# A change to a kernel

A Trainium2 kernel in raw Bass for eight cores. Each change is traced through the code before it is run; then its result is given, and at the end why.

## The inputs

From the reference program:

~~~python
D_MODEL = 1024
BATCH = 4
SEQ = 8192
DEPTH = 1
CHUNK = 64
MIX_WIDTH = D_MODEL
CONV_WIDTH = D_MODEL // 2
CONV_HEADS = 8
CONV_K = 31
GMLP_WIDTH = D_MODEL // 2
GMLP_HEADS = 8
GMLP_HEAD_DIM = GMLP_WIDTH // GMLP_HEADS
GMLP_CHUNK = 2 * CHUNK
IN_WIDTH = 2 * CONV_WIDTH + 2 * GMLP_WIDTH
D_FF = 2816
FFN_CONV_K = 3
NORM_EPS = 1e-6
LN_EPS = 1e-5
kernel_name = "hybrid_conformer_gmlp_convffn_block"
def setup_inputs(seed: int = 0) -> dict:
    key = jax.random.key(seed)
    ks = jax.random.split(key, 24)
    f32 = jnp.float32
    nrm = lambda k, s, scale: jax.random.normal(k, s, f32) * scale
    L = DEPTH
    return {
        "x": jax.random.normal(ks[0], (BATCH, SEQ, D_MODEL), f32),
        "mix_norm_g": 1.0 + nrm(ks[1], (L, D_MODEL), 0.02),
        "w_in": nrm(ks[2], (L, D_MODEL, IN_WIDTH), D_MODEL ** -0.5),
        "b_in": nrm(ks[3], (L, IN_WIDTH), 0.02),
        "conv_a_w": nrm(ks[4], (L, CONV_K, CONV_WIDTH), CONV_K ** -0.5),
        "conv_a_b": nrm(ks[5], (L, CONV_WIDTH), 0.02),
        "ln_a_g": 1.0 + nrm(ks[6], (L, CONV_WIDTH), 0.02),
        "ln_a_b": nrm(ks[7], (L, CONV_WIDTH), 0.02),
        "ln_b_g": 1.0 + nrm(ks[8], (L, GMLP_WIDTH), 0.02),
        "ln_b_b": nrm(ks[9], (L, GMLP_WIDTH), 0.02),
        "w_spatial": nrm(ks[10], (L, GMLP_HEADS, GMLP_CHUNK, GMLP_CHUNK), GMLP_CHUNK ** -0.5),
        "b_spatial": 1.0 + nrm(ks[11], (L, GMLP_HEADS, GMLP_CHUNK), 0.02),
        "w_out": nrm(ks[12], (L, MIX_WIDTH, D_MODEL), MIX_WIDTH ** -0.5),
        "ffn_norm_g": 1.0 + nrm(ks[13], (L, D_MODEL), 0.02),
        "w_up": nrm(ks[14], (L, D_MODEL, 2 * D_FF), D_MODEL ** -0.5),
        "conv_f_w": nrm(ks[15], (L, FFN_CONV_K, 2 * D_FF), FFN_CONV_K ** -0.5),
        "conv_f_b": nrm(ks[16], (L, 2 * D_FF), 0.02),
        "w_down": nrm(ks[17], (L, D_FF, D_MODEL), D_FF ** -0.5),
        "final_norm_g": 1.0 + nrm(ks[18], (D_MODEL,), 0.02),
    }
~~~

## The kernel

This version passes the check below. Parts that the changes do not touch are left out, as marked.

~~~python
import numpy as np
from contextlib import ExitStack
import concourse.bass as bass
import concourse.mybir as mybir
from concourse.bass_utils import run_bass_kernel_spmd
F32 = mybir.dt.float32
BF16 = mybir.dt.bfloat16
AF = mybir.ActivationFunctionType
ALU = mybir.AluOpType
NCORES = 8
D = 1024
SEQ = 8192
TOK = 4096
HALO = 128
TT = 512
NT = TOK // TT
DFF = 2816
NFC = DFF // 128
KD = D // 128
RMS_EPS = 1e-6
LN_EPS = 1e-5
NSLOT = 4
NSET = 3
SLOT_EL = 4096
NUNIT = 23
C_G1, C_G2, C_G3 = 0, 8, 16
C_BIN = 24
C_CB = 36
C_LAG = 40
C_LAB = 44
C_CFW = 48
C_CFB = 180
C_HM = 224
# ... lines 34 to 39 left out
EDGES = ((0, 8), (8, 16), (16, 22))
IN_COLS = {0: 512, 1: 0, 2: 1024, 3: 1536}
DN_GROUPS = ((0, 8), (8, 8), (16, 6))
G_COL = {"g1": C_G1, "g2": C_G2, "g3": C_G3}
K_MASK, K_TAPS, K_IDENT, K_TAPSF, NK = 0, 128, 256, 288, 412
def tile_len(ti):
    return HALO if ti == 0 else TT
def tile_col(ti):
# ... lines 48 to 57 stand in the diff
    return 1 - ti if ti < 2 else ti
def norm_order(which, ti):
    return [("sq", which, ti), ("stat", which, ti), ("y", which, ti, 0), ("y", which, ti, 1)]
# ... lines 61 to 77 stand in the diff
    for ti in range(1, NT + 1):
        between = {}
        def put(slot, *stages):
# ... lines 81 to 91 stand in the diff
            put(1, n3[1], n3[2])
            put(2, n3[3])
            for i in range(4):
                put(3 + i, ("store", ti - 1, (2 * i, 2 * i + 1)))
            if far <= NT:
                for i, stage in enumerate(load_x(far)):
                    put(7 + i, stage)
# ... lines 99 to 101 left out
        if nxt <= NT:
# ... lines 103 to 109 left out
            n2 = norm_order("g2", nxt)
            if far <= NT:
                n1 = norm_order("g1", far)
# ... lines 113 to 123 left out
        for slot, stage in enumerate(units):
# ... lines 125 to 132 left out
def unit_of(stage):
    if stage[0] in ("in", "out"):
        return stage[2]
    if stage[0] == "invv":
        return 3
    if stage[0] == "up":
        return 6 + stage[2]
    if stage[0] == "dn":
        return 17 + stage[2] * 3 + stage[3]
    return None
def bank_plan(order):
    count = [0] * 8
    plan = {}
    idle = list(range(8))
    def take(label, hold=False):
        b = idle.pop(0)
        if not hold:
            idle.append(b)
        count[b] += 1
        plan[label] = (b, count[b])
    def release(label):
        idle.append(plan[label][0])
    for stage in order:
        kind = stage[0]
# ... lines 157 to 172 left out
        elif kind == "st2":
            take(("mean", stage[1]), hold=True)
            take(("msq", stage[1]), hold=True)
        elif kind == "lna":
            release(("mean", stage[1]))
            release(("msq", stage[1]))
        elif kind == "out":
            for e in range(4):
                take(("out", stage[1], (stage[2] - 4) * 4 + e))
        elif kind == "up":
# ... lines 183 to 190 stand in the diff
                for i in range(4):
                    take(("dn", ti, sw * 4 + i), hold=True)
            if gi == 2:
                for i in range(4):
                    release(("dn", ti, sw * 4 + i))
    return plan
def last_group(stage):
    if stage[0] == "in":
        return stage + (3,)
    if stage[0] == "invv":
        return stage + (tile_len(stage[1]) // 128 - 1,)
# ... lines 202 to 208 stand in the diff
    dt = nc.dram_tensor
    xs_d = dt("xs", [128, KD * (HALO + TOK)], F32, kind="ExternalInput").ap()
    w_all = dt("w_all", [NUNIT, 128, SLOT_EL], F32, kind="ExternalInput").ap()
    vecs_d = dt("vecs", [128, NV], F32, kind="ExternalInput").ap()
    tiles_d = dt("tiles", [128, 512], F32, kind="ExternalInput").ap()
    cvt_d = dt("cvt", [128, 4, 512], F32, kind="ExternalInput").ap()
    small_d = dt("small", [128, NK], F32, kind="ExternalInput").ap()
    outT = dt("outT", [D, TOK], F32, kind="ExternalOutput").ap()
    scr = dt("scr", [NUNIT, 128, SLOT_EL + 64], BF16, kind="Internal").ap()
    outT_v = outT.rearrange("(k p) t -> p k t", p=128)
# ... lines 219 to 237 stand in the diff
        if casts:
            cast_total[slot] += 16
            fills.append(("cast", cast_total[slot]))
        else:
            load_total[slot] += 16
            fills.append(("load", load_total[slot]))
        if keeps[n]:
            keep_total[slot] += 16
# ... lines 246 to 248 left out
    with ExitStack() as es:
        sem = lambda name: es.enter_context(nc.semaphore(name))
# ... lines 251 to 253 left out
        w_cast = [sem(f"w_cast{i}") for i in range(NSLOT)]
        w_full = [sem(f"w_full{i}") for i in range(NSLOT)]
        w_kept = [sem(f"w_kept{i}") for i in range(NSLOT)]
        o_done = [sem(f"o_done{k}") for k in range(KD)]
        full = [sem(f"ps_full{b}") for b in range(8)]
        free = [sem(f"ps_free{b}") for b in range(8)]
        p_zero = sem("p_zero")
        d_zero = sem("d_zero")
        d_const = sem("d_const")
        d_wsm = sem("d_wsm")
        d_lbb = sem("d_lbb")
# ... lines 265 to 270 stand in the diff
        a_gv = sem("a_gv")
        d_bn = sem("d_bn")
        a_rsb = sem("a_rsb")
        d_vln = sem("d_vln")
        d_sgu = sem("d_sgu")
        d_cev = sem("d_cev")
# ... lines 277 to 289 left out
        sb = lambda name, shape, dtp: es.enter_context(nc.sbuf_tensor(name, shape, dtp))
        ring = [sb(f"ring{i}", [128, SLOT_EL], BF16) for i in range(NSLOT)]
# ... lines 292 to 294 left out
        mx = sb("mx", [128, KD, TT], BF16)
        a = sb("a", [128, 4 * (31 + TT)], BF16)
        a_i = a[:].rearrange("p (t c) -> p t c", c=4)
        a_p = a[:].rearrange("p (c t) -> p c t", c=4)
        ash = sb("ash", [128, 16 * (TT + 28)], BF16)
        ash_i = ash[:].rearrange("p (j t c) -> p j t c", j=4, c=4)
        ash_p = ash[:].rearrange("p (j c t) -> p j c t", j=4, c=4)
        cu = sb("cu", [128, 4, TT], F32)
        vt = sb("vt", [128, 4, 512], F32)
        vln = sb("vln", [128, 4, 512], BF16)
# ... lines 305 to 311 left out
        acc = [[sb(f"acc{i}{j}", [128, TT], F32) for j in range(2)] for i in range(NSET)]
        hist = sb("hist", [128, NFC, 2, 2 + 4 * NT], F32)
        bbuf = [sb(f"bb{i}", [128, TT], F32) for i in range(2)]
        ed = [sb(f"ed{i}", [128, NFC, 2, 2], F32) for i in range(2)]
        bsp = sb("bsp", [128, 4, 128], F32)
        yh = sb("yh", [128, KD, 2], BF16)
        yc_h = sb("yc_h", [128, KD, 2], BF16)
        diag = sb("diag", [128, 128, 32], BF16)
        small = acc[0][0]
# ... lines 321 to 324 left out
        wsm = sb("wsm", [128, 8, 128], BF16)
        tiles = sb("tiles_s", [128, 512], F32)
        vecs = sb("vecs_s", [128, NV], F32)
        onesm = sb("onesm", [128, 128], BF16)
# ... lines 329 to 331 left out
        rsb = sb("rsb", [128, 4], F32)
        psb = [es.enter_context(nc.psum_tensor(f"ps{i}", [128, 512], F32)) for i in range(8)]
        xh = xbuf[0][:, 0:2, :].rearrange("p a (k t) -> p (a k) t", t=HALO)
        sq2 = g[:, 0:8, :]
        y1_h = g[:, 8:10, :].rearrange("p a (k t) -> p (a k) t", t=HALO)
        mx_h = g[:, 10:12, :].rearrange("p a (k t) -> p (a k) t", t=HALO)
# ... lines 338 to 344 stand in the diff
        hc_t = acc[2][1][:, 128:376].rearrange("p (i c t) -> p i c t", i=2, c=4)
# ... lines 346 to 352 stand in the diff
        block = es.enter_context(nc.Block())
        vcol = lambda c: vecs[:, c:c + 1]
        bank = lambda label: psb[plan[label][0]]
        full_of = lambda label: (full[plan[label][0]], plan[label][1])
# ... lines 357 to 363 stand in the diff
        vt_no = lambda ti: {1: 0, 0: 4}[ti] if ti < 2 else 5 + (ti - 2) * 4
        def x_of(which, ti, k):
            if ti == 0:
                return xh[:, k, HALO - norm_len(which, ti):HALO]
            return xbuf[ti % NX][:, k, :]
        def sq_of(which, ti, k):
            if ti == 0:
                return mx_h[:, k, :] if which == "g1" else y1_h[:, k, 0:2]
            return sq2[:, k, :] if (which, ti) == ("g1", 2) else mx[:, k, :]
        rstd_of = lambda which, ti: st_r_h[:, 0:norm_len(which, ti)] if ti == 0 else st_r[:]
        y1_of = lambda ti: y1_h if ti == 0 else y1
        cu_of = lambda ti: cu_h if ti == 0 else cu
        vt_of = lambda ti: vt_h if ti == 0 else vt
        vln_of = lambda ti: vln_h if ti == 0 else vln
# ... lines 378 to 383 left out
        def unit_read(n):
            s = uses[n]
            if s[0] != "dn":
                return full_of(last_group(s))
            if s[3] == 2:
                return full_of(("dn", s[1], s[2] * 4 + 3))
            return (dn_read, 4 * (s[1] - 1) + 2 * s[2] + s[3] + 1)
        dn_read = sem("dn_read")
        @block.tensor
        def _(pe):
            def group(label, pairs, out, ready=()):
                b, n = plan[label]
                if n > 1:
                    pe.wait_ge(free[b], n - 1)
                for i, (lhsT, rhs) in enumerate(pairs):
                    if i < len(ready):
                        pe.wait_ge(*ready[i])
                    mm = pe.matmul(out, lhsT, rhs, start=(i == 0), stop=(i == len(pairs) - 1))
                mm.then_inc(full[b], 1)
            for stage in order:
                kind = stage[0]
# ... lines 405 to 411 stand in the diff
                    b, use = plan[stage]
                    if use > 1:
                        pe.wait_ge(free[b], use - 1)
                    for ch in range(4):
                        for hh in range(2):
                            for i in range(2):
                                mm = pe.matmul(psb[b][64 * hh:64 * hh + 64, ch * 128:(ch + 1) * 128],
                                               lbb[i][:, ch * 128 + hh * 64:ch * 128 + hh * 64 + 64],
                                               wsm[:, 2 * ch + hh, :], start=i == 0, stop=i == 1)
                    mm.then_inc(full[b], 1)
                elif kind == "stat":
                    _, which, ti = stage
                    T = norm_len(which, ti)
                    m = norm_no[which, ti]
                    if m == 0:
                        pe.wait_ge(d_const, 2)
                    group(stage, [(onesm[:], sq_of(which, ti, k)) for k in range(KD)], bank(stage)[:, 0:T],
# ... lines 429 to 440 stand in the diff
                    for s in range(tile_len(ti) // 128):
                        group(stage + (s,), [(y1_of(ti)[:, k, s * 128:(s + 1) * 128], w[:, k, :]) for k in range(KD)], bank(stage + (s,))[:, :])
                elif kind == "sp":
                    _, ti, ch = stage
                    nsub = tile_len(ti) // 128
                    pe.wait_ge(d_vln, vt_no(ti) + nsub)
# ... lines 447 to 464 stand in the diff
                    taken = lambda j, c0: ash_i[:, j, c0:c0 + T, ch] if interleaved(ti) else ash_p[:, j, ch, c0:c0 + T]
                    for q in range(8):
                        for j in range(4):
                            mm = pe.matmul(psb[b][32 * j:32 * j + 32, 0:T], diag[:, (4 * ch + j) * 8 + q, :],
                                           taken(j, 4 * q), start=q == 0, stop=q == 7, tile_position=(0, 32 * j))
                    mm.then_inc(full[b], 1)
                elif kind == "st2":
                    ti = stage[1]
                    T = late_len(ti)
                    sums = [("mean", ti), ("msq", ti)]
                    for ch in range(4):
# ... lines 476 to 479 left out
                        for i, label in enumerate(sums):
                            b, use = plan[label]
                            if ch == 0 and use > 1:
                                pe.wait_ge(free[b], use - 1)
                            mm = pe.matmul(psb[b][:, 0:T], ones5[:], yc_of(ti)[:, 4 * i + ch, :], start=ch == 0, stop=ch == 3)
                            if ch == 3:
                                mm.then_inc(full[b], 1)
                elif kind == "out":
                    _, ti, u = stage
                    T = late_len(ti)
# ... lines 490 to 495 left out
                elif kind == "up":
                    _, ti, j = stage
                    w = slot_w(n)
                    for pr in range(2):
                        jj = 2 * j + pr
                        wg = lambda k: w[:, k, 2 * pr * 128:(2 * pr + 1) * 128]
                        wv = lambda k: w[:, k, (2 * pr + 1) * 128:(2 * pr + 2) * 128]
# ... lines 503 to 522 stand in the diff
                    for i in range(4):
                        b, use = plan[("dn", ti, sw * 4 + i)]
                        if gi == 0 and use > 1:
                            pe.wait_ge(free[b], use - 1)
                        for c in range(cnt):
                            mm = pe.matmul(psb[b][:, :], rv[:, c, i * 128:(i + 1) * 128], g[:, f0 + c, :],
                                           start=f0 + c == 0, stop=f0 + c == NFC - 1)
                        if gi == 2 and i < 3:
                            mm.then_inc(full[b], 1)
                    if gi < 2:
                        mm.then_inc(dn_read, 1)
                    else:
                        mm.then_inc(full[b], 1)
        @block.scalar
        def _(act):
            def gate_tail(ti, jj):
# ... lines 539 to 544 stand in the diff
                    _, which, ti = stage
                    m = norm_no[which, ti]
                    if m > 0:
                        before = [x for x in norm_no if norm_no[x] == m - 1][0]
                        act.wait_ge(*full_of(("stat",) + before))
                    if which == "g1":
                        if ti > 2:
                            act.wait_ge(*full_of(("out", ti - 1, 7)))
# ... lines 553 to 562 left out
                elif kind == "y" and stage[3] == 0:
                    _, which, ti, _ = stage
                    T = norm_len(which, ti)
# ... lines 566 to 570 left out
                    elif ti > 0:
                        act.wait_ge(d_y, m * KD)
                    act.wait_ge(*full_of(label))
                    act.activation(out=rstd, in_=bank(label)[:, 0:T], func=AF.Ln, bias=vcol(C_EPSR),
                                   scale=1.0).then_inc(rsem(label), 1)
                    act.wait_ge(*free_of(label))
# ... lines 577 to 592 stand in the diff
                    for s in range(tile_len(ti) // 128):
                        act.wait_ge(*free_of(stage + (s,)))
                        act.activation(out=vt_of(ti)[:, s, :], in_=vt_of(ti)[:, s, :], func=AF.Gelu).then_inc(a_gv, 1)
                elif kind == "vln":
                    ti = stage[1]
                    nsub = tile_len(ti) // 128
                    act.wait_ge(d_bn, 2 * (vt_no(ti) + nsub))
                    _, var, rs = bn_of(ti)
                    if ti > 1:
                        act.wait_ge(d_vln, vt_no(ti))
                    act.activation(out=rs[:, 0:nsub], in_=var[:, 0:nsub, 1], func=AF.Ln, bias=vcol(C_EPSL),
                                   scale=1.0).then_inc(a_rsb, 1)
                    act.wait_ge(a_rsb, 2 * turn(ti) + 1)
                    act.activation(out=rs[:, 0:nsub], in_=rs[:, 0:nsub], func=AF.Exp, scale=-0.5).then_inc(a_rsb, 1)
                elif kind == "conv":
                    _, ti, ch = stage
                    T = tile_len(ti)
# ... lines 610 to 617 stand in the diff
                    act.activation(out=yc_of(ti)[:, 4 + ch, :], in_=src, func=AF.Square, bias=vcol(C_CB + ch),
                                   scale=1.0).then_inc(rsem(stage), 1)
                elif kind == "lna":
                    ti = stage[1]
                    _, var, rs = ln_of(ti)
                    act.wait_ge(*free_of(("msq", ti)))
# ... lines 624 to 627 left out
                    act.activation(out=rs, in_=rs, func=AF.Exp, scale=-0.5).then_inc(a_ra, 1)
                    for ch in range(4):
                        act.wait_ge(d_lna, 8 * turn(ti) + 2 * ch + 2)
                        act.activation(out=mix_of(ti, ch), in_=cc_of(ti, ch), func=AF.Silu, bias=vcol(C_LAB + ch),
                                       scale=vcol(C_LAG + ch)).then_inc(a_silu, 1)
                elif kind == "up":
                    _, ti, j = stage
                    for jj in (2 * j, 2 * j + 1):
# ... lines 636 to 645 stand in the diff
                        if no >= NSET:
                            act.wait_ge(p_g, no - NSET + 1)
                        act.activation(out=ag[:, 2:TT], in_=bank(gate)[:, 2:TT], func=AF.Identity,
                                       bias=vcol(C_CFB + jj), scale=vcol(C_CFW + 88 + jj))
                        act.activation(out=bbuf[jj % 2][:, 2:TT], in_=bank(gate)[:, 1:TT - 1], func=AF.Identity, bias=0.0,
                                       scale=vcol(C_CFW + 44 + jj)).then_inc(a_up, 1)
                        act.wait_ge(*full_of(val))
                        act.activation(out=av[:, 2:TT], in_=bank(val)[:, 2:TT], func=AF.Identity,
                                       bias=vcol(C_CFB + NFC + jj), scale=vcol(C_CFW + 88 + NFC + jj)).then_inc(a_up, 1)
                        if jj > 0:
# ... lines 656 to 661 stand in the diff
                    act.wait_ge(p_edge, 18 * (ti - 1) + 6 * grp + 6)
                    act.activation(out=ed[1][:, f0:f1, 0, :], in_=ed[0][:, f0:f1, 0, :], func=AF.Silu).then_inc(a_edge, 1)
        @block.vector
        def _(dve):
            dve.memset(onesm[:], 1.0 / D).then_inc(d_const, 1)
            dve.memset(ones5[:], 1.0 / 512).then_inc(d_const, 1)
            for stage in order:
# ... lines 669 to 683 left out
                elif kind == "y":
# ... lines 685 to 687 left out
                    for k in range(4 * half, 4 * half + 4):
                        src = x_of(which, ti, k)
                        if which == "g3":
                            dst = src
                            dve.wait_ge(*free_of(("dn", ti, k)))
                        elif which == "g1":
                            dst = y1_of(ti)[:, k, :]
                        else:
                            dst = yh[:, k, :] if ti == 0 else y[:, k, :]
                            dve.wait_ge(*free_of(("out", ti, k)))
                        dve.scalar_tensor_tensor(out=dst, in0=src, scalar=vcol(G_COL[which] + k), in1=rstd_of(which, ti),
                                                 op0=ALU.mult, op1=ALU.mult).then_inc(d_y, 1)
# ... lines 700 to 713 stand in the diff
                    sums, var, _ = bn_of(ti)
                    if ti == 1:
                        dve.wait_ge(*free_of(("bsp",)))
                    nsub = tile_len(ti) // 128
                    for s in range(nsub + 1):
                        if s < nsub:
                            label = stage + (s,)
                            dve.wait_ge(*full_of(label))
# ... lines 722 to 728 left out
                elif kind == "vln":
# ... lines 730 to 732 left out
                    for s in range(tile_len(ti) // 128):
                        dve.tensor_scalar(out=vln_of(ti)[:, s, :], in0=vt_of(ti)[:, s, :], scalar1=var[:, s, 0:1], scalar2=rs[:, s:s + 1],
                                          op0=ALU.subtract, op1=ALU.mult).then_inc(d_vln, 1)
                elif kind == "sp":
# ... lines 737 to 742 stand in the diff
                    if ch == 0:
# ... lines 744 to 757 stand in the diff
                        dve.wait_ge(*free_of(("in", 0, 1, e)))
                    dve.tensor_scalar(out=a_i[:, 0:30, :], in0=a_h[:, HALO - 30:HALO, :], scalar1=vcol(C_HM),
# ... lines 760 to 766 stand in the diff
                        dve.memset(a_p[:, 0:3, 30 + TT], 0.0).then_inc(d_zero, 1)
                    dve.tensor_copy(out=new, in_=old).then_inc(d_cev, 1)
                elif kind == "hconv":
                    for i in range(2):
                        dve.tensor_tensor(out=hc_t[:, i, :, :], in0=a_h[:, HALO - 32 + i:HALO - 1 + i, :].rearrange("p t c -> p c t"),
                                          in1=taps_f, op=ALU.mult).then_inc(d_hconv, 1)
                    dve.wait_ge(d_hconv, 2)
                    dve.tensor_reduce(out=hc_s, in_=hc_t, op=ALU.add, axis=mybir.AxisListType.X).then_inc(d_hconv, 1)
# ... lines 775 to 780 left out
                elif kind == "lna":
                    ti = stage[1]
                    T = late_len(ti)
# ... lines 784 to 829 left out
                elif kind == "dn" and stage[3] == 2:
                    _, ti, sw, _ = stage
                    for dc in range(sw * 4, sw * 4 + 4):
# ... lines 833 to 836 left out
                        dve.tensor_tensor(out=dst, in0=dst, in1=bank(label)[:, :], op=ALU.add).then_inc(rsem(label), 1)
        @block.gpsimd
        def _(pool):
            def gate_mul(ti, jj):
                ag, av = acc[set_of(ti, jj)]
                pool.wait_ge(a_gate, up_no(ti, jj) + 1)
                pool.wait_ge(*free_of(("val", ti, jj)))
                if jj == 0 and ti > 1:
# ... lines 845 to 867 stand in the diff
                        ag = acc[set_of(ti, jj)][0]
                        pool.wait_ge(*free_of(("gate", ti, jj)))
                        pool.tensor_tensor(out=ag[:, 2:TT], in0=ag[:, 2:TT], in1=bbuf[jj % 2][:, 2:TT], op=ALU.add).then_inc(p_add, 1)
                        if jj > 0:
# ... lines 872 to 874 left out
                elif kind == "edge":
                    _, ti, grp = stage
                    f0, f1 = EDGES[grp]
                    h0 = 4 * (ti - 1)
                    e0 = 18 * (ti - 1) + 6 * grp
                    spread = lambda c: (vecs[:, c:c + 44].rearrange("p (v j) -> p j v", v=2)[:, f0:f1, :]
                                        .unsqueeze(3).to_broadcast([128, f1 - f0, 2, 2]))
                    raw = lambda tap: hist[:, f0:f1, :, h0 + tap:h0 + tap + 2]
# ... lines 883 to 889 stand in the diff
                            pool.wait_ge(p_edge, e0 + 3)
                        pool.tensor_tensor(out=e_term, in0=raw(tap), in1=spread(C_CFW + 44 * tap), op=ALU.mult).then_inc(p_edge, 1)
                        pool.wait_ge(p_edge, e0 + 2 * tap)
                        pool.tensor_tensor(out=e_sum, in0=e_sum, in1=e_term, op=ALU.add).then_inc(p_edge, 1)
                    pool.wait_ge(p_edge, e0 + 5)
                    pool.tensor_tensor(out=e_sum, in0=e_sum, in1=spread(C_CFB), op=ALU.add).then_inc(p_edge, 1)
                elif kind == "edgemul":
                    _, ti, grp = stage
                    f0, f1 = EDGES[grp]
                    no = 3 * (ti - 1) + grp + 1
                    pool.wait_ge(p_edge, 6 * no)
                    pool.wait_ge(a_edge, no)
                    pool.tensor_tensor(out=g[:, f0:f1, 0:2], in0=ed[1][:, f0:f1, 0, :], in1=ed[0][:, f0:f1, 1, :],
                                      op=ALU.mult).then_inc(p_edgemul, 1)
        @block.sync
# ... lines 905 to 928 stand in the diff
                    loaded += 1
                if kind == "keep":
                    for n in range(NSLOT):
                        keep(n)
                if kind == "shift":
                    ti = stage[1]
                    T = tile_len(ti)
                    sp.wait_ge(d_cev, ti)
                    if ti == 1:
                        sp.wait_ge(p_zero, 1)
                    else:
                        sp.wait_ge(*full_of(("conv", ti - 1, 3)))
                    if interleaved(ti - 1) and not interleaved(ti):
                        sp.wait_ge(d_zero, 1)
                    for e in range(4):
# ... lines 944 to 949 stand in the diff
                                dst, src = ash_p[32 * r:32 * r + 32, j, :, :], a_p[32 * j:32 * j + 32, :, r:r + T + 28]
                            sp.dma_start(out=dst, in_=src).then_inc(s_shift, 16)
                elif kind == "lx":
                    _, ti, part = stage
                    T = tile_len(ti)
                    k = 2 * part
# ... lines 956 to 961 stand in the diff
                        sp.wait_ge(o_done[k], 16 * (ti - NX))
                        sp.wait_ge(o_done[k + 1], 16 * (ti - NX))
                    kn = 2 if ti else KD
# ... lines 965 to 971 stand in the diff
                    _, ti, ks = stage
                    oc = (ti - 1) * TT
                    for k in ks:
                        sp.wait_ge(d_y, norm_no["g3", ti] * KD + k + 1)
                        sp.dma_start(out=outT_v[:, k, oc:oc + TT], in_=xbuf[ti % NX][:, k, :]).then_inc(o_done[k], 16)
            for k in range(KD):
                sp.wait_ge(o_done[k], 16 * NT)
# ... lines 979 to 982 left out
    for u, c0 in IN_COLS.items():
# ... lines 984 to 1023 left out
    small = np.empty((128, NK), np.float32)
# ... lines 1025 to 1032 left out
        t0 = half * TOK
# ... lines 1034 to 1055 left out
~~~

## The check

Each version is built for the chip and then run in the instruction-level simulator with its race detector on. The run must end, and the outputs must be finite and agree with the reference within bounds. A version can fail by a data race, a semaphore race, a deadlock, NaN or inf, wrong values, a read of memory that it has not written, or a refusal by the build. The simulator fills memory that was never written with NaN and refuses most reads of bytes that still belong to an earlier tile. The race detector takes semaphore waits and drains, with what follows from them, as order. Queue order serves between TensorE's matmuls and transposes, except in the row-tile case below; on another engine it does not order a compute instruction's write after an earlier compute instruction's read, whatever the distance. It also counts as data races, when nothing orders them, two engines on one PSUM bank and 32-partition quadrant, reads included; two matmuls from different row tiles of one tiling mode into one bank and quadrant; and two Pool instructions in which different Q7 cores both read or both write the same 16 partitions, the cores being counted from each operand's start partition. A wait on an engine's compute instruction covers its earlier compute instructions. Most reads of SBUF or PSUM bytes last written under another tensor's name are refused, padding included.

## Change 1, to the kernel above

~~~diff
--- before.py
+++ after.py
@@ -48,10 +48,12 @@
     return 0 if ti == 0 else HALO + (ti - 1) * TT
 def late_len(ti):
     return 2 if ti == 0 else TT
+def first_col(ti, u):
+    return 0 if ti else (HALO - 32 if u < 2 else HALO - 2)
 def norm_len(which, ti):
     return late_len(ti) if which == "g2" else tile_len(ti)
 def kept_late(u):
-    return u >= 17 or (u >= 6 and u % 2 == 1)
+    return u >= 17 or u in (4, 5) or (u >= 6 and u % 2 == 1)
 def interleaved(ti):
     return ti <= 2
 def turn(ti):
@@ -61,17 +63,17 @@
 def load_x(ti):
     return [("lx", ti, part) for part in range(4 if ti else 1)]
 def start_order():
-    order = load_x(1) + load_x(0)
     n1, n0, n2 = norm_order("g1", 1), norm_order("g1", 0), norm_order("g1", 2)
-    order += [n1[0], n1[1], n1[2], n1[3], n0[0], n0[1], n0[2], n0[3]]
-    order += [("in", 1, 0), ("in", 0, 0), ("in", 0, 1), ("cev", 0), ("in", 1, 1)]
-    order += load_x(2) + [("shift", 1), ("keep",), ("wsm",), ("diag",)]
-    order += [("in", 1, 2), ("in", 0, 2), ("bsp",), ("invv", 1), ("invv", 0), ("vln", 1), ("vln", 0), n2[0]]
-    order += [("sp", 1, ch) for ch in range(4)] + [("hconv",)] + [("sp", 0, ch) for ch in range(4)] + [n2[1], n2[2], n2[3], ("cev", 1)]
-    order += [("conv", 1, ch) for ch in range(4)] + [("st2", 1), ("st2", 0), ("lna", 1), ("lna", 0), ("in", 2, 0)]
+    order = load_x(1) + load_x(0) + n1 + [n0[0], ("in", 1, 0)] + n0[1:]
+    order += [("in", 1, 1), ("in", 0, 0), ("in", 0, 1), ("cev", 0), ("shift", 1)]
+    order += load_x(2) + [("keep",), ("wsm",), ("diag",)]
+    order += [("in", 1, 2), ("in", 0, 2), ("bsp",), ("invv", 1), ("invv", 0), ("vln", 1), ("vln", 0), ("hconv",), ("cev", 1)]
+    order += [n2[0]] + [("conv", 1, ch) for ch in range(3)] + [n2[1]] + [("sp", 1, ch) for ch in range(4)]
+    order += [n2[2], n2[3], ("conv", 1, 3), ("st2", 1), ("lna", 1), ("in", 2, 0)]
+    order += [("sp", 0, ch) for ch in range(4)] + [("st2", 0), ("lna", 0), ("in", 2, 1), ("shift", 2)]
     order += [("out", 1, 4), ("out", 0, 4), ("out", 1, 5), ("out", 0, 5)]
     m1, m0 = norm_order("g2", 1), norm_order("g2", 0)
-    order += [m1[0], m0[0], ("in", 2, 1), m1[1], m0[1], m1[2], m1[3], m0[2], m0[3], ("in", 2, 2), ("shift", 2)]
+    order += [m1[0], m0[0], ("in", 2, 2), m1[1], m0[1], m1[2], m1[3], m0[2], m0[3], ("invv", 2)]
     return order
 def stage_order():
     order = start_order()
@@ -81,11 +83,10 @@
             between.setdefault(slot, []).extend(stages)
         nxt, far = ti + 1, ti + 2
         if ti == 1:
-            put(0, ("invv", 2))
             put(1, ("vln", 2))
             put(2, ("cev", 2))
             for i, stage in enumerate(load_x(3)):
-                put(i, stage)
+                put(8 + i, stage)
         else:
             n3 = norm_order("g3", ti - 1)
             put(0, n3[0])
@@ -183,8 +184,8 @@
             for jj in (2 * stage[2], 2 * stage[2] + 1):
                 take(("gate", stage[1], jj))
                 take(("val", stage[1], jj))
-                if stage[1] == 1:
-                    take(("yh", jj))
+            if stage[1] == 1:
+                take(("yh", stage[2]))
         elif kind == "dn":
             _, ti, sw, gi = stage
             if gi == 0:
@@ -202,7 +203,7 @@
     if stage[0] == "out":
         return ("out", stage[1], (stage[2] - 4) * 4 + 3)
     if stage[0] == "up":
-        return ("yh", 2 * stage[2] + 1) if stage[1] == 1 else ("val", stage[1], 2 * stage[2] + 1)
+        return ("yh", stage[2]) if stage[1] == 1 else ("val", stage[1], 2 * stage[2] + 1)
     return None
 def build_nc():
     nc = bass.Bass("TRN2", target_bir_lowering=False)
@@ -219,19 +220,30 @@
     order = stage_order()
     plan = bank_plan(order)
     norm_no = {s[1:]: m for m, s in enumerate(x for x in order if x[0] == "sq")}
-    uses, use_no = [], {}
-    for s in order:
-        if unit_of(s) is None:
+    uses, use_no, last_at = [], {}, []
+    for i, s in enumerate(order):
+        u = unit_of(s)
+        if u is None:
             continue
-        if uses and unit_of(uses[-1]) == unit_of(s):
-            uses[-1] = s
+        held = [n for n, x in enumerate(uses) if unit_of(x) == u]
+        if held and (held[-1] == len(uses) - 1 or (s[0] == "in" and s[1] <= 2 and u < 2)):
+            n = held[-1]
+            uses[n], last_at[n] = s, i
         else:
+            n = len(uses)
             uses.append(s)
-        use_no[s] = len(uses) - 1
+            last_at.append(i)
+        use_no[s] = n
+    slot_of, prior, holder = list(range(NSLOT)), [None] * NSLOT, list(range(NSLOT))
+    for n in range(NSLOT, len(uses)):
+        slot = min(range(NSLOT), key=lambda i: last_at[holder[i]])
+        slot_of.append(slot)
+        prior.append(holder[slot])
+        holder[slot] = n
     fills, keeps, kept_count, scratch = [], [], [], {}
     cast_total, load_total, keep_total, seen = [0] * NSLOT, [0] * NSLOT, [0] * NSLOT, [0] * NUNIT
     for n, s in enumerate(uses):
-        u, slot = unit_of(s), n % NSLOT
+        u, slot = unit_of(s), slot_of[n]
         casts = seen[u] == 0 or (seen[u] == 1 and kept_late(u))
         keeps.append(seen[u] == (1 if kept_late(u) else 0))
         seen[u] += 1
@@ -265,6 +277,7 @@
         d_diag = sem("d_diag")
         d_hconv = sem("d_hconv")
         s_shift = sem("s_shift")
+        s_half = sem("s_half")
         a_sq = sem("a_sq")
         a_rstd = sem("a_rstd")
         d_y = sem("d_y")
@@ -338,7 +351,7 @@
         vln_h = g[:, 12:13, :]
         a_h = g[:, 13, :].rearrange("p (t c) -> p t c", c=4)
         yc1 = g[:, 14:22, :]
-        cc1 = (vt[:, 0, :], acc[0][1][:], acc[1][0][:], small[:])
+        cc1 = (acc[0][1][:], acc[1][0][:], small[:], vt[:, 0, :])
         cu_h = acc[1][1][:].rearrange("p (c t) -> p c t", c=4)
         vt_h = acc[2][0][:].unsqueeze(1)
         st_r_h = acc[2][1][:, 0:HALO]
@@ -346,7 +359,7 @@
         hc_s = acc[2][1][:, 376:384].rearrange("p (i c) -> p i c", i=2)
         cc_h = acc[2][1][:, 384:392].rearrange("p (c i) -> p c i", c=4)
         st_mu_h, st_t_h, st_ra_h = acc[2][1][:, 392:394], acc[2][1][:, 394:396], acc[2][1][:, 396:398]
-        sg_h = bbuf[0][:, 0:HALO]
+        sg_h = bbuf[0][:, 0:2]
         bst_h = bbuf[1][:, 0:6].unsqueeze(1)
         bag_h = bbuf[1][:, 6:8].unsqueeze(1)
         rsb_h = bbuf[1][:, 8:9]
@@ -357,7 +370,7 @@
         free_of = lambda label: (free[plan[label][0]], plan[label][1])
         fsem = lambda label: full[plan[label][0]]
         rsem = lambda label: free[plan[label][0]]
-        slot_w = lambda n: ring[n % NSLOT][:].rearrange("p (k e) -> p k e", k=KD)
+        slot_w = lambda n: ring[slot_of[n]][:].rearrange("p (k e) -> p k e", k=KD)
         up_no = lambda ti, jj: (ti - 1) * NFC + jj
         set_of = lambda ti, jj: up_no(ti, jj) % NSET
         x_loads = lambda ti, part: ti // NX + (1 if ti % NX or part == 0 else 0)
@@ -405,7 +418,7 @@
                 n = use_no.get(stage)
                 if n is not None:
                     how, count = fills[n]
-                    pe.wait_ge((w_cast if how == "cast" else w_full)[n % NSLOT], count)
+                    pe.wait_ge((w_cast if how == "cast" else w_full)[slot_of[n]], count)
                 if kind == "bsp":
                     pe.wait_ge(d_lbb, 2)
                     pe.wait_ge(d_wsm, 8)
@@ -429,12 +442,13 @@
                           [(a_sq, m * KD + k + 1) for k in range(KD)])
                 elif kind == "in":
                     _, ti, u = stage
+                    c0 = first_col(ti, u)
                     T = tile_len(ti)
                     w = slot_w(n)
                     for e in range(4):
                         label = stage + (e,)
                         normed = [(d_y, norm_no["g1", ti] * KD + k + 1) for k in range(KD)] if u == 0 and e == 0 else ()
-                        group(label, [(w[:, k, e * 128:(e + 1) * 128], y1_of(ti)[:, k, :]) for k in range(KD)], bank(label)[:, 0:T], normed)
+                        group(label, [(w[:, k, e * 128:(e + 1) * 128], y1_of(ti)[:, k, c0:T]) for k in range(KD)], bank(label)[:, 0:T - c0], normed)
                 elif kind == "invv":
                     ti = stage[1]
                     w = slot_w(n)
@@ -447,18 +461,20 @@
                     b, use = plan[stage]
                     if use > 1:
                         pe.wait_ge(free[b], use - 1)
+                    t0 = first_col(ti, 2)
                     for s in range(nsub):
                         for hh in range(2):
                             c0 = ch * 128 + hh * 64
-                            mm = pe.matmul(psb[b][64 * hh:64 * hh + 64, s * 128:(s + 1) * 128], vln_of(ti)[:, s, c0:c0 + 64],
-                                           wsm[:, 2 * ch + hh, :], start=True, stop=True)
+                            mm = pe.matmul(psb[b][64 * hh:64 * hh + 64, s * 128:(s + 1) * 128 - t0], vln_of(ti)[:, s, c0:c0 + 64],
+                                           wsm[:, 2 * ch + hh, t0:128], start=True, stop=True)
                     mm.then_inc(full[b], 1)
                 elif kind == "conv":
                     _, ti, ch = stage
                     T = tile_len(ti)
                     if ti == 1:
                         pe.wait_ge(d_diag, 1)
-                    pe.wait_ge(s_shift, 16 * 16 * ti)
+                        pe.wait_ge(s_half, 16 * 8)
+                    pe.wait_ge(s_shift, 16 * (16 * ti - 8))
                     b, use = plan[stage]
                     if use > 1:
                         pe.wait_ge(free[b], use - 1)
@@ -503,20 +519,21 @@
                         normed = [(d_y, norm_no["g2", ti] * KD + k + 1) for k in range(KD)] if jj == 0 else ()
                         group(("gate", ti, jj), [(wg(k), y[:, k, :]) for k in range(KD)], bank(("gate", ti, jj))[:, :], normed)
                         group(("val", ti, jj), [(wv(k), y[:, k, :]) for k in range(KD)], bank(("val", ti, jj))[:, :])
-                        if ti == 1:
-                            b, use = plan[("yh", jj)]
-                            if jj == 0:
-                                pe.wait_ge(d_y, norm_no["g2", 0] * KD + KD)
-                            if use > 1:
-                                pe.wait_ge(free[b], use - 1)
-                            for v, wf in ((0, wg), (1, wv)):
-                                for k in range(KD):
-                                    mm = pe.matmul(psb[b][:, 2 * v:2 * v + 2], wf(k), yh[:, k, :], start=k == 0, stop=k == KD - 1)
-                            mm.then_inc(full[b], 1)
+                    if ti == 1:
+                        b, use = plan[("yh", j)]
+                        if j == 0:
+                            pe.wait_ge(d_y, norm_no["g2", 0] * KD + KD)
+                        if use > 1:
+                            pe.wait_ge(free[b], use - 1)
+                        for i in range(4):
+                            for k in range(KD):
+                                mm = pe.matmul(psb[b][:, 2 * i:2 * i + 2], w[:, k, i * 128:(i + 1) * 128], yh[:, k, :],
+                                               start=k == 0, stop=k == KD - 1)
+                        mm.then_inc(full[b], 1)
                 elif kind == "dn":
                     _, ti, sw, gi = stage
                     f0, cnt = DN_GROUPS[gi]
-                    rv = ring[n % NSLOT][:, 0:cnt * 512].rearrange("p (c e) -> p c e", c=cnt)
+                    rv = ring[slot_of[n]][:, 0:cnt * 512].rearrange("p (c e) -> p c e", c=cnt)
                     if sw == 0:
                         pe.wait_ge(p_g, up_no(ti, f0 + cnt - 1) + 1)
                         pe.wait_ge(p_edgemul, 3 * (ti - 1) + gi + 1)
@@ -539,6 +556,8 @@
                 ag = acc[set_of(ti, jj)][0]
                 act.wait_ge(p_add, up_no(ti, jj) + 1)
                 act.activation(out=ag[:, 2:TT], in_=ag[:, 2:TT], func=AF.Silu).then_inc(a_gate, 1)
+            act.wait_ge(d_const, 1)
+            act.activation(out=rsb[:, 0:1], in_=onesm[:, 0:1], func=AF.Square)
             for stage in order:
                 kind = stage[0]
                 if kind == "sq":
@@ -577,16 +596,17 @@
                     act.activation(out=rstd, in_=rstd, func=AF.Exp, scale=-0.5).then_inc(a_rstd, 1)
                 elif kind == "in" and stage[2] in (0, 2):
                     _, ti, u = stage
+                    c0 = first_col(ti, u)
                     T = tile_len(ti)
                     for e in range(4):
                         label = stage + (e,)
                         act.wait_ge(*full_of(label))
                         if u == 0:
-                            act.activation(out=cu_of(ti)[:, e, :], in_=bank(label)[:, 0:T], func=AF.Sigmoid,
+                            act.activation(out=cu_of(ti)[:, e, c0:T], in_=bank(label)[:, 0:T - c0], func=AF.Sigmoid,
                                            bias=vcol(C_BIN + 4 + e), scale=1.0).then_inc(rsem(label), 1)
                         else:
                             act.wait_ge(*free_of(("in", ti, 1, e)))
-                            act.activation(out=cu_of(ti)[:, e, :], in_=bank(label)[:, 0:T], func=AF.Gelu,
+                            act.activation(out=cu_of(ti)[:, e, c0:T], in_=bank(label)[:, 0:T - c0], func=AF.Gelu,
                                            bias=vcol(C_BIN + 8 + e), scale=1.0).then_inc(rsem(label), 1)
                 elif kind == "invv":
                     ti = stage[1]
@@ -610,8 +630,10 @@
                     act.wait_ge(*full_of(stage))
                     if ti > 1:
                         act.wait_ge(d_sgu, turn(ti) * 4 + ch + 1)
+                    elif ch == 2:
+                        act.wait_ge(d_hconv, 2)
                     elif ch == 3:
-                        act.wait_ge(d_hconv, 2)
+                        act.wait_ge(d_vln, vt_no(1) + 1)
                     src = bank(stage)[:, 0:T]
                     act.activation(out=cc_of(ti, ch), in_=src, func=AF.Identity, bias=vcol(C_CB + ch), scale=1.0)
                     act.activation(out=yc_of(ti)[:, ch, :], in_=src, func=AF.Identity, bias=vcol(C_CB + ch), scale=1.0)
@@ -636,10 +658,6 @@
                         no = up_no(ti, jj)
                         ag, av = acc[set_of(ti, jj)]
                         gate, val = ("gate", ti, jj), ("val", ti, jj)
-                        if ti == 1:
-                            act.wait_ge(*full_of(("yh", jj)))
-                            act.activation(out=hist[:, jj, :, 0:2], in_=bank(("yh", jj))[:, 0:4].rearrange("p (a b) -> p a b", a=2),
-                                           func=AF.Identity, bias=0.0, scale=vcol(C_HM)).then_inc(rsem(("yh", jj)), 1)
                         act.wait_ge(*full_of(gate))
                         if no >= 2:
                             act.wait_ge(p_add, no - 1)
@@ -656,6 +674,11 @@
                             gate_tail(ti, jj - 1)
                         if jj == NFC - 1:
                             gate_tail(ti, jj)
+                    if ti == 1:
+                        act.wait_ge(*full_of(("yh", j)))
+                        act.activation(out=hist[:, 2 * j:2 * j + 2, :, 0:2],
+                                       in_=bank(("yh", j))[:, 0:8].rearrange("p (j a b) -> p j a b", j=2, a=2),
+                                       func=AF.Identity, bias=0.0, scale=vcol(C_HM)).then_inc(rsem(("yh", j)), 1)
                 elif kind == "edgemul":
                     _, ti, grp = stage
                     f0, f1 = EDGES[grp]
@@ -700,14 +723,15 @@
                 elif kind == "in" and stage[2] == 1:
                     ti = stage[1]
                     T = tile_len(ti)
-                    if ti > 0:
+                    c0 = first_col(ti, 1)
+                    if ti > 1:
                         dve.wait_ge(d_cev, ti)
                     for e in range(4):
                         label = stage + (e,)
                         dve.wait_ge(*free_of(("in", ti, 0, e)))
                         dve.wait_ge(*full_of(label))
-                        dve.scalar_tensor_tensor(out=a_h[:, :, e] if ti == 0 else a_i[:, 30:30 + T, e] if interleaved(ti) else a_p[:, e, 30:30 + T], in0=bank(label)[:, 0:T],
-                                                 scalar=vcol(C_BIN + e), in1=cu_of(ti)[:, e, :], op0=ALU.add, op1=ALU.mult).then_inc(rsem(label), 1)
+                        dve.scalar_tensor_tensor(out=a_h[:, c0:T, e] if ti == 0 else a_i[:, 30:30 + T, e] if interleaved(ti) else a_p[:, e, 30:30 + T], in0=bank(label)[:, 0:T - c0],
+                                                 scalar=vcol(C_BIN + e), in1=cu_of(ti)[:, e, c0:T], op0=ALU.add, op1=ALU.mult).then_inc(rsem(label), 1)
                 elif kind == "invv":
                     ti = stage[1]
                     v = vt_of(ti)
@@ -737,6 +761,7 @@
                     _, ti, ch = stage
                     T = tile_len(ti)
                     nsub = T // 128
+                    t0 = first_col(ti, 2)
                     sg = sg_h if ti == 0 else st_t
                     label = stage
                     dve.wait_ge(*full_of(label))
@@ -744,14 +769,14 @@
                         dve.wait_ge(*free_of(("bsp",)))
                     else:
                         dve.wait_ge(d_sgu, turn(ti) * 4 + ch)
-                    dve.scalar_tensor_tensor(out=sg.rearrange("p (s t) -> p s t", t=128),
-                                             in0=bank(label)[:, 0:T].rearrange("p (s t) -> p s t", t=128),
+                    dve.scalar_tensor_tensor(out=sg.rearrange("p (s t) -> p s t", s=nsub),
+                                             in0=bank(label)[:, 0:T - t0].rearrange("p (s t) -> p s t", s=nsub),
                                              scalar=vcol(C_LBG + ch),
-                                             in1=bsp[:, ch, :].unsqueeze(1).to_broadcast([128, nsub, 128]),
+                                             in1=bsp[:, ch, t0:128].unsqueeze(1).to_broadcast([128, nsub, 128 - t0]),
                                              op0=ALU.mult, op1=ALU.add).then_inc(rsem(label), 1)
                     dve.wait_ge(*free_of(label))
                     dve.wait_ge(*free_of(("in", ti, 2, ch)))
-                    dve.tensor_tensor(out=(mx_h if ti == 0 else mx)[:, 4 + ch, :], in0=sg, in1=cu_of(ti)[:, ch, :],
+                    dve.tensor_tensor(out=(mx_h if ti == 0 else mx)[:, 4 + ch, t0:T], in0=sg, in1=cu_of(ti)[:, ch, t0:T],
                                       op=ALU.mult).then_inc(d_sgu, 1)
                 elif kind == "cev" and stage[1] == 0:
                     for e in range(4):
@@ -760,7 +785,8 @@
                                       scalar2=None, op0=ALU.mult).then_inc(d_cev, 1)
                 elif kind == "cev":
                     ti = stage[1]
-                    dve.wait_ge(s_shift, 16 * 16 * ti)
+                    dve.wait_ge(s_half, 16 * 8)
+                    dve.wait_ge(s_shift, 16 * (16 * ti - 8))
                     old = a_i[:, TT:TT + 30, :].rearrange("p t c -> p c t") if interleaved(ti) else a_p[:, :, TT:TT + 30]
                     new = a_i[:, 0:30, :].rearrange("p t c -> p c t") if interleaved(ti + 1) else a_p[:, :, 0:30]
                     if interleaved(ti) and not interleaved(ti + 1):
@@ -845,23 +871,31 @@
                     pool.wait_ge(*full_of(("dn", ti - 1, 7)))
                 pool.tensor_tensor(out=g[:, jj, 2:TT], in0=ag[:, 2:TT], in1=av[:, 2:TT], op=ALU.mult).then_inc(p_g, 1)
             loaded = 0
-            for part in range(3):
+            for part in range(2):
                 pool.wait_ge(x_in[1][part], 16)
-            for stage in order:
+            for at, stage in enumerate(order):
                 kind = stage[0]
                 n = use_no.get(stage)
-                while n is not None and loaded < min(n + NSLOT, len(uses)):
-                    slot = loaded % NSLOT
+                while n is not None and loaded < len(uses) and (loaded < NSLOT or last_at[prior[loaded]] < at):
+                    slot = slot_of[loaded]
                     u = unit_of(uses[loaded])
                     if fills[loaded][0] == "cast":
                         if loaded >= NSLOT:
-                            pool.wait_ge(*unit_read(loaded - NSLOT))
-                            if kept_count[loaded - NSLOT]:
-                                pool.wait_ge(w_kept[slot], kept_count[loaded - NSLOT])
+                            pool.wait_ge(*unit_read(prior[loaded]))
+                            if kept_count[prior[loaded]]:
+                                pool.wait_ge(w_kept[slot], kept_count[prior[loaded]])
                         pool.dma_start(out=ring[slot][:, 0:unit_cols(u)], in_=w_all[u, :, 0:unit_cols(u)]).then_inc(w_cast[slot], 16)
                     loaded += 1
                     if loaded == NSLOT:
                         pool.memset(a_i[:, 30 + TT, :], 0.0).then_inc(p_zero, 1)
+                if kind == "shift" and stage[1] == 1:
+                    pool.wait_ge(d_cev, 1)
+                    for e in range(4):
+                        pool.wait_ge(*free_of(("in", 1, 1, e)))
+                    for r in range(4):
+                        for j in (1, 3):
+                            pool.dma_start(out=ash_i[32 * r:32 * r + 32, j, :, :],
+                                           in_=a_i[32 * j:32 * j + 32, r:r + TT + 28, :]).then_inc(s_half, 16)
                 if kind == "up":
                     _, ti, j = stage
                     for jj in (2 * j, 2 * j + 1):
@@ -883,7 +917,7 @@
                     e_sum, e_term = ed[0][:, f0:f1, :, :], ed[1][:, f0:f1, :, :]
                     pool.wait_ge(d_hist, 2 * NFC * (ti - 1) + 2 * f1)
                     if ti == 1:
-                        pool.wait_ge(*free_of(("yh", f1 - 1)))
+                        pool.wait_ge(*free_of(("yh", (f1 - 1) // 2)))
                     pool.tensor_tensor(out=e_sum, in0=raw(0), in1=spread(C_CFW), op=ALU.mult).then_inc(p_edge, 1)
                     for tap in (1, 2):
                         if tap == 2:
@@ -905,24 +939,24 @@
         def _(sp):
             sp.dma_start(out=vecs[:], in_=vecs_d).then_inc(cst_vecs, 16)
             def keep(n):
-                u, slot = unit_of(uses[n]), n % NSLOT
+                u, slot = unit_of(uses[n]), slot_of[n]
                 sp.wait_ge(w_cast[slot], fills[n][1])
                 sp.dma_start(out=scr[u, :, 0:unit_cols(u)], in_=ring[slot][:, 0:unit_cols(u)]).then_inc(w_kept[slot], 16)
             loaded, kept = NSLOT, NSLOT
-            for stage in order:
+            for at, stage in enumerate(order):
                 kind = stage[0]
                 n = use_no.get(stage)
                 while n is not None and kept <= n:
                     if keeps[kept]:
                         keep(kept)
                     kept += 1
-                while n is not None and n >= 2 and loaded < min(n + NSLOT, len(uses)):
+                while n is not None and loaded < len(uses) and last_at[prior[loaded]] < at:
                     u = unit_of(uses[loaded])
-                    slot = loaded % NSLOT
+                    slot = slot_of[loaded]
                     if fills[loaded][0] == "load":
-                        sp.wait_ge(*unit_read(loaded - NSLOT))
-                        if kept_count[loaded - NSLOT]:
-                            sp.wait_ge(w_kept[slot], kept_count[loaded - NSLOT])
+                        sp.wait_ge(*unit_read(prior[loaded]))
+                        if kept_count[prior[loaded]]:
+                            sp.wait_ge(w_kept[slot], kept_count[prior[loaded]])
                         home, count = scratch[u]
                         sp.wait_ge(w_kept[home], count)
                         sp.dma_start(out=ring[slot][:, 0:unit_cols(u)], in_=scr[u, :, 0:unit_cols(u)]).then_inc(w_full[slot], 16)
@@ -944,6 +978,8 @@
                         sp.wait_ge(*free_of(("in", ti, 1, e)))
                     for r in range(4):
                         for j in range(4):
+                            if ti == 1 and j % 2:
+                                continue
                             if interleaved(ti):
                                 dst, src = ash_i[32 * r:32 * r + 32, j, :, :], a_i[32 * j:32 * j + 32, r:r + T + 28, :]
                             else:
@@ -956,6 +992,8 @@
                     c0 = KD * tile_col(ti) + k * T
                     if ti == 2 and part == 0:
                         sp.wait_ge(w_cast[NSLOT - 1], 16)
+                    if ti == 0:
+                        sp.wait_ge(w_cast[0], 16)
                     if ti == NX:
                         sp.wait_ge(d_y, norm_no["g2", 0] * KD + KD)
                     if ti > NX:
@@ -965,7 +1003,6 @@
                     dst = xbuf[ti % NX][:, k:k + 2, :] if ti else xh
                     sp.dma_start(out=dst, in_=xs_d[:, c0:c0 + kn * T].rearrange("p (k t) -> p k t", t=T)).then_inc(x_in[ti % NX][part], 16)
                     if ti == 0:
-                        sp.wait_ge(w_cast[0], 16)
                         for cdst, csrc in ((vt[:], cvt_d), (small[:, 0:NK], small_d), (tiles[:], tiles_d)):
                             sp.dma_start(out=cdst, in_=csrc).then_inc(cst, 16)
                 elif kind == "store":
~~~

### Trace

1. Hunks in order.
- `first_col` is added, and `kept_late` gains units 4 and 5.
- `start_order` is rearranged. `invv 2` moves into it, and the tile 3 loads move to slots 8 to 11.
- One `yh` bank is taken per up unit instead of per jj.
- Ring slots come from `slot_of`/`prior`/`last_at`, and tile 2's use of units 0 and 1 extends the held use.
- Semaphore `s_half` is new. `cc1` is rotated and `sg_h` shrinks to two columns.
- PE: narrowed `in`/`sp` for tile 0, new conv waits, and the grouped `yh` matmuls.
- ACT: a dummy Square into `rsb`, narrowed `in`, moved conv waits, and the `hist` write moved.
- DVE: narrowed `in`/`sp`, a changed `d_cev` wait, and `cev` waiting on `s_half`.
- Pool: two x parts awaited instead of three, the new load rule, half of shift 1's DMAs, and a new `yh` index.
- SP: the new load rule, odd j skipped in shift 1, and the `w_cast[0]` wait moved before the `xh` load.

2. Ring slots. The first uses are units 0, 1, 2 and 3 in slots 0 to 3. Units 0 and 1 stay held until `("in", 2, 0)` and `("in", 2, 1)`. The next refill goes to the slot with the smallest `last_at`, which is unit 2, last used at `("in", 0, 2)`. Pool refills only when `last_at[prior[loaded]] < at`, then waits `unit_read(prior[loaded])`. A later `in 2 2` or `invv 2` is a fresh use with its own fill count. Could a stage need a unit not yet issued? A use's slot is freed by an earlier stage, and the `while` runs at the stage that needs it. The scan shows no cycle.

3. Start-up waits. Pool waits `x_in[1][0]` and `[1]`, which SP issues first, and then casts at `("in", 1, 0)`. SP's `lx 0` now waits `w_cast[0]` >= 16, and that cast depends only on tile 1's loads. No cycle forms. `lx 2` waits `w_cast[3]`, and all four casts are issued in one pass of Pool's loop before it reaches shift 1. This closes.

4. `in 1 1` on DVE no longer waits `d_cev`. It writes `a_i[:, 30:542]`, `cev 0` writes `a_i[:, 0:30]`, and Pool's memset writes `a_i[:, 542]`. The three are disjoint. `in 2 1` still waits `d_cev` >= 2, and `cev 1` supplies the second increment.

5. Shift 1 is now split. SP issues j = 0 and 2 on `s_shift` (8 DMAs, 128), and Pool issues j = 1 and 3 on `s_half` (8 DMAs, 128). Conv 1 and `cev 1` wait `s_half` >= 128 and `s_shift` >= 16 * 8 = 128. For tile 2 the count is 16 * 24 = 384 = 128 + 256. The totals agree.

6. What does each half of shift 1 wait for? The source is `a_i[32*j:32*j+32, r:r+T+28, :]`. With T = 512 the columns are 0 to 539 for r = 0 and 3 to 542 for r = 3. Column 542 is `30 + TT`, which only `pool.memset(a_i[:, 30 + TT, :], 0.0).then_inc(p_zero, 1)` writes. SP waits `sp.wait_ge(p_zero, 1)` before its half. The added Pool block has `pool.wait_ge(d_cev, 1)` and four `pool.wait_ge(*free_of(("in", 1, 1, e)))`, and no wait on `p_zero`.

7. Could something else order that memset before Pool's r = 3 DMAs? Its own increment goes to `p_zero`, and the printed waiter is SP's shift 1. The waits Pool does make are on DVE instructions (`cev 0`, `in 1 1`). Those follow PE work that needs `w_cast` of slots 0 and 1, whose DMAs Pool started before the memset. The printed lines show no Pool instruction after the memset and before shift 1 that another engine waits on: the fifth cast cannot start, since unit 2's last use comes later in the order, and `wsm` and `diag` also come later. So no chain covers it.

8. Does Pool's program order cover it? A DMA moves bytes asynchronously on the SDMA engines, and the Trainium skill's GPSIMD page warns that consecutive Pool instructions are no barrier between the Q7 cores: a core may start the next while others still write the previous one's output. It asks for a wait on the producer's completion semaphore. Here the memset spans all eight cores' partitions, while the DMA reads partitions 32 to 63 or 96 to 127. Under the check, order for this pair comes from waits and drains, and Pool's queue order does not serve. The write of column 542 and its DMA read, r = 3 with j = 1 and 3, are unordered.

9. The dummy Square writes `rsb[:, 0:1]` after `d_const` >= 1, which covers `onesm`. The later Ln into `rsb` waits `d_bn`, whose DVE instructions follow waits on later ACT `in` activations, so the dummy is covered.

10. Rotated `cc1`: ch 2 overwrites `small` after `d_hconv` >= 2. The other printed users, `d_diag` and `d_wsm`, were waited by PE before conv 1. Ch 3 writes `vt[:, 0, :]` after `d_vln` >= 1, which is the DVE read of subtile 0. Both close.

11. Tile 0 narrowing: `hconv` reads `a_h` from column 96, exactly `HALO - 32`. `cev 0` reads from 98. The `sp` output covers columns 126 and 127, and `sg_h` of two columns matches `128 - t0` = 2. Shapes fit.

12. `yh`: four matmul groups write columns 0 to 7 of one bank one after another; each restarts the bits and completes its sum before the next, so no partial sum is lost. ACT reads eight columns as (j, a, b), matching gate and value per jj. The edge waits on index `(f1 - 1) // 2`, which is 3, 7 and 10. This holds.

13. Weighing: slots, counts, shapes and the rotated scratch stand up on the printed lines. The one fault is Pool's half of shift 1 reading column 542 with no wait on `p_zero`. It exists on every schedule, since the ordering is missing whatever the timing. The bytes would usually already be zero, so values would stay right and the race detector is what would object. The forecast is a data race between the memset and Pool's shift DMAs.

Verdict before the run: it fails with a data race (chance of passing: 14 in 100).

### Result

The version failed with a data race.

~~~text
RaceCondition: Single-core race (core 0)
READ(a) without proper synchronization with prior op WRITE(a) which is Pool instruction #9, but this READ is only synchronized with Pool instructions through #4. The current op is SDMA packets on SWDGE queue 0 (qPoolDynamic) engines 0,1,2,3,4,5,6,7,8,9,10,11,12,13,14,15 (#10 on engine 0).
Prior Instruction I-15202 :  PL Memset out=[dt.bfloat16@a_set+2168:[[2172, 128], [1, 4]]] mode=Const constant=0  update:S[p_zero]++1
Current Instruction I-15214 :  PL DMACopy out=[dt.bfloat16@ash_set+831600:[[8640, 32], [1, 2160]]] in=[dt.bfloat16@a_set+69516:[[2172, 32], [1, 2160]]] queue=qPoolDynamic mode=Copy oob_is_err=True cce_op=AluOpType.bypass single_packet=False ant_dge_precooked=False  update:S[s_half]+=16
~~~

## Trying a fix

Steps 6 to 8 of the trace found this fault. The WRITE is Pool instruction #9, the memset of `a_i[:, 30 + TT, :]` that raises `p_zero`; the READ is the `s_half` DMA into `ash`, synchronized with Pool only through #4. The added Pool block must itself wait for `p_zero` before its copies.

~~~diff
--- before.py
+++ after.py
@@ -890,4 +890,5 @@
                         pool.memset(a_i[:, 30 + TT, :], 0.0).then_inc(p_zero, 1)
                 if kind == "shift" and stage[1] == 1:
+                    pool.wait_ge(p_zero, 1)
                     pool.wait_ge(d_cev, 1)
                     for e in range(4):
~~~

The wait on `p_zero` orders the memset before all eight of Pool's shift DMAs. The memset is issued in the first refill pass, earlier in Pool's own stream, so the wait cannot deadlock, and `p_zero` reaches exactly 1. The remaining risk is a second fault behind the first: the split shift, the reused slots or the moved scratch buffers in lines left out. The printed counts agree, so a pass is more likely than not. Chance of passing: 72 in 100.

The patched version passed the check.

The pass confirms that the added wait removes the reported race and that no second fault lay behind it for this check; the patched version was not run on a chip. It cures the fault and keeps the split shift. Only the `r` = 3 copies read column 542, so the six copies for `r` = 0 to 2 are ordered after the memset without need. The other half, on SP, already has its wait.

## Why change 1 failed

The deciding rule is the stated check's: order comes from waits and drains, and on an engine other than TensorE queue order does not stand in for them between a compute instruction and a DMA issued after it.

In the passing kernel all 16 DMAs of shift 1 were issued on SP behind `sp.wait_ge(p_zero, 1)`, which protected them. The half that moved to Pool lost that guard.

Whether a chip could be harmed is not shown; the Trainium skill's GPSIMD page says completion holds back only what waits on the semaphore. The waits between make a stale read improbable (not run).

The trace in hindsight. Steps 6 to 8 decided it, and the pass of the patched version bears them out.

One word is too wide. Step 6 says column 542 is one "which only" the memset "writes". Later planar tiles write `a_p[:, e, 30:30 + T]`; for e = 3 that is elements 1659 to 2170, which includes 2168 to 2170 of the same bytes. Before shift 1 the claim holds, so the finding stands.

The first result settles step 7's doubt: no chain covers the memset. That step's remark that `wsm` and `diag` come later is borne out by the printed `start_order`; which engine runs them is left out. Step 9's claim on `rsb` leans on left-out lines, and step 10's "other printed users" of `small` are not printed: only the waits on `d_diag` and `d_wsm` are. Neither brought a fault in the patched version. Step 13's "usually already be zero" is a guess, not run.

To carry over. When part of a DMA group moves to another issuing engine, keep every order that the old issuer's waits gave the moved bytes, by the same wait, by another chain of waits that covers it or by an explicit drain, even where the producer sits on the new issuer's own queue.
